# A change to a kernel

A Trainium2 kernel in raw Bass. Each change is traced through the code before it is run; then its result is given, and at the end why.

## The inputs

From the reference program:

~~~python
D_MODEL = 1024
BATCH = 1
SEQ = 256
DEPTH = 2
PLE_DIM = 256
GRID_W = 64
NA_HEADS = 8
NA_HEAD_DIM = 64
NA_ROWS = 8
NA_COLS = 16
NA_BAND = 2 * NA_COLS
NA_NCB = GRID_W // NA_COLS
NA_WIDTH = NA_HEADS * NA_HEAD_DIM
MLA_HEADS = 8
MLA_NOPE = 64
MLA_ROPE = 32
MLA_V = 64
MLA_Q_LORA = 768
MLA_KV_LORA = 256
MLA_WIDTH = MLA_HEADS * MLA_V
ROPE_THETA = 10000.0
Q_BLOCK = 128
N_IN = 3 * NA_WIDTH + MLA_Q_LORA + MLA_KV_LORA + MLA_ROPE + 2 * D_MODEL
D_FF = 2816
N_EXPERTS = 8
TOP_K = 2
D_FF_EXPERT = 3584
N_DENSE = (DEPTH + 1) // 2
N_MOE = DEPTH // 2
DEEPNORM_ALPHA = (2 * DEPTH) ** 0.25
DEEPNORM_BETA = (8 * DEPTH) ** -0.25
LN_EPS = 1e-5
RMS_EPS = 1e-6
MASK_VALUE = -1e30
DEPTH_2 = 1
HEAD_DIM = 64
N_HEADS_A = 4
N_HEADS_C = 4
N_HEADS_D = 4
CONV_CH = 4 * HEAD_DIM
CONV_K = 3
MIX_WIDTH = (N_HEADS_A + N_HEADS_C + N_HEADS_D) * HEAD_DIM + CONV_CH
N_GROUPS = MIX_WIDTH // HEAD_DIM
BLOCK = 128
CMP_LEN = 32
CMP_STRIDE = 16
CMP_HIDDEN = 256
SEL_BLOCK = 64
N_SELECT = 16
def setup_inputs(seed=0):
    out = dict(first_inputs(seed))
    for name, value in second_inputs(seed + 1).items():
        if name != "x":
            out[name + "_2"] = value
    return out
def setup_inputs(seed=0):
    import zlib
    import numpy as np
    out = dict(_drawn_inputs(seed))
    spreads = {}
    factors = {'b_gate': 8.0,
     'q_norm_g': 8.0,
     'w_uq': 2.714,
     'kv_norm_g': 8.0,
     'na_rpb': 8.0,
     'moe_b_router': 3.648,
     'b_gate_2': 8.0,
     'g_q_nsa_2': 8.0,
     'g_k_cmp_2': 8.0,
     'g_k_slc_2': 8.0,
     'g_k_win_2': 8.0,
     'pe_k_cmp_2': 7.783,
     'g_q_dil_2': 8.0,
     'g_k_dil_2': 8.0,
     'g_out_2': 3.729,
     'g_ffn_2': 4.663}
    for name, (base, spread) in spreads.items():
        noise = np.random.default_rng([zlib.crc32(name.encode()), seed]).standard_normal(out[name].shape)
        drawn = base * np.exp(spread * noise) if base else spread * noise
        out[name] = jnp.asarray(drawn.astype(out[name].dtype))
    for name, factor in factors.items():
        out[name] = (out[name] * factor).astype(out[name].dtype)
    return out
~~~

## The kernel

This version passes the check below. Parts that the changes do not touch are left out, as marked.

~~~python
from contextlib import ExitStack
import numpy as np
import concourse.bass as bass
from concourse import mybir
from concourse.alu_op_type import AluOpType as ALU
F32 = mybir.dt.float32
F32R = mybir.dt.float32r
I32 = mybir.dt.int32
U32 = mybir.dt.uint32
ACT = mybir.ActivationFunctionType
AX_X = mybir.AxisListType.X
P = 128
SEQ = 256
QT = SEQ // P
D = 1024
DT = D // P
# ... lines 17 to 61 left out
SLOTS, SLOT = 7, 4096
RING = SLOTS - 2
# ... lines 64 to 93 left out
SHORTS = 6
# ... lines 95 to 112 left out
    out, at = {}, 0
# ... lines 114 to 176 left out
def build(nc, t):
    with ExitStack() as ctx:
        base_of = {}
        def sb(name, shape, dt=F32):
            base_of[name] = -(-nc.sbuf_base // 32) * 32
            return ctx.enter_context(nc.sbuf_tensor(name, shape, dt))
        def parts(name, of, shape, first=0):
            return nc.alloc_sbuf_tensor_at(name, shape, F32R, offset=base_of[of] + 4 * first)
        def sem(name):
            return ctx.enter_context(nc.semaphore(name))
        ring = sb("weight_ring", [P, SLOTS, SLOT])
# ... lines 188 to 211 left out
        def tiles(ap, n):
            return ap.rearrange("p (t s) -> p t s", t=n)
        def const(name):
            return consts[:, slice(*CONST_AT[name])]
        def param(name):
            return params[:, slice(*PARAM_AT[name])]
        ring_lo = [parts(f"weights_rest{i}", "weight_ring", [P, SLOT], SLOT * i) for i in range(SLOTS)]
# ... lines 219 to 225 left out
        merged_parts = [parts("merged_short", "arena_mla", [P, DT, SEQ]), parts("merged_rest", "arena_mla", [P, DT, SEQ], 2048)]
        gates = [work, z]
        q_nope, q_rope, k_nope, k_rope = cut(arena_mla, [NOPE_TILES * SEQ, ROPE_TILES * SEQ, NOPE_TILES * SEQ, SEQ])
        q_nope, q_rope, k_nope = tiles(q_nope, NOPE_TILES), tiles(q_rope, ROPE_TILES), tiles(k_nope, NOPE_TILES)
        o_na, o_mla = [tiles(a, 4) for a in cut(arena_o, [1024, 1024])]
        na_bias = arena_bias[:, :].rearrange("p (h j c) -> p h j c", h=NA_H, j=BIAS_ROWS)
# ... lines 232 to 237 stand in the diff
        ff_silu = arena_mla[:, 2048:3072].rearrange("p (b s) -> p b s", b=2)
        assert base_of["arena_o"] == base_of["work"] + 5 * 4 * DT * SEQ
        ff_x_both = parts("ffn_in_both", "work", [P, 6, DT * SEQ])[:, 0:6:5, :]
        ff_up = std[:, :, :].rearrange("p t s -> p (t s)")
        ff_x = [tiles(ff_x_both[:, i, :], DT) for i in range(2)]
        ff_h = [parts("ffn_hidden_short", "arena_mla", [P, 4, 2, SEQ]), parts("ffn_hidden_rest", "probs", [P, 4, 2, SEQ])]
        assert base_of["probsT"] == base_of["probs"] + 4 * QT * 2 * SEQ
        ff_w = [parts(f"ffn_weights_short{b}", "arena_gate", [P, 2048], 2048 * (1 - b)) for b in range(2)]
        x_tok = arena_bias[:, 0:2048].rearrange("p (t d) -> p t d", t=QT)
        GROUP_W = 4 * CAP
        x_hi = parts("tokens_short", "arena_mla", [P, DT, CAP])
        x_lo = parts("tokens_rest", "arena_mla", [P, DT, CAP], DT * CAP)
        h_hi = parts("hidden_short", "arena_gate", [P, 2, 4, CAP])
        h_lo = parts("hidden_rest", "arena_gate", [P, 2, 4, CAP], 2 * GROUP_W)
# ... lines 252 to 255 left out
        shorts = [parts(f"expert_short{i}", of, [P, 2048], first) for i, (of, first) in enumerate(
# ... lines 257 to 306 left out
        act_ps = [ctx.enter_context(nc.psum_tensor(f"act_ps{i}", [P, 512], F32)) for i in range(2)]
# ... lines 308 to 320 left out
        act_tile_ready, act_tile_done = sem("act_tile_ready"), sem("act_tile_done")
# ... lines 322 to 345 left out
        scores_ready, max_ready, exp_done = sem("scores_ready"), sem("max_ready"), sem("exp_done")
        probs_ready, probsT_ready, probsT_copied = sem("probs_ready"), sem("probsT_ready"), sem("probsT_copied")
        pv_ready, out_copied = sem("pv_ready"), sem("out_copied")
        routed, exp_gap, sel_ready, overflow_ready = sem("routed"), sem("exp_gap"), sem("sel_ready"), sem("overflow_ready")
        moe_here = [sem(f"moe_here{i}") for i in range(SLOTS)]
# ... lines 351 to 357 stand in the diff
        heads_short, heads_split = sem("heads_short"), sem("heads_split")
        heads_w_short, heads_w_split = sem("heads_w_short"), sem("heads_w_split")
        last_y, last_scattered, turn_added = [sem(f"last_y{i}") for i in range(2)], sem("last_scattered"), sem("turn_added")
        y_weighed, place_moved = sem("y_weighed"), sem("place_moved")
        moe_x_short, moe_x_ready = sem("moe_x_short"), sem("moe_x_ready")
# ... lines 363 to 473 left out
        for at, (dmas, what) in enumerate(plan):
# ... lines 475 to 566 left out
        layer_pairs, hybrid_pairs = layer_jobs // 2, hybrid_jobs // 2
        block = ctx.enter_context(nc.Block())
        @block.sync
        def _(sp):
# ... lines 571 to 579 left out
            def load_experts(turn):
# ... lines 581 to 587 left out
                def rest(e):
# ... lines 589 to 628 left out
        def _(pool):
            def load_bias(l):
                pool.dma_start(arena_bias[:, :], t["na_rpb"][l]).then_inc(bias_loaded, 16)
            def mask_bias(l):
                pool.wait_ge(bias_loaded, 16 * (l + 1))
                mask = const("na_mask").unsqueeze(1).to_broadcast([P, BIAS_ROWS, GRID_W])
                for h in range(NA_H):
                    nc.gpsimd.tensor_tensor(na_bias[:, h], na_bias[:, h], mask, ALU.add).then_inc(bias_masked, 1)
# ... lines 637 to 676 left out
            pool.wait_ge(act_tile_done, x_tok_at)
# ... lines 678 to 683 left out
            pool.dma_start(first_rows[0:CAP, :], rows_in[0:CAP, :]).then_inc(first_rows_here, 16)
# ... lines 685 to 698 left out
            pool.wait_ge(act_tile_done, tiles_before[first_in2][0] + 2)
# ... lines 700 to 706 left out
            pool.wait_ge(act_tile_done, conv_inputs - 1)
# ... lines 708 to 717 left out
            pool.wait_ge(act_tile_done, conv_inputs)
            nc.gpsimd.tensor_tensor(grp[:, 2:4, :], conv, cvb, ALU.mult).then_inc(conv_done, 1)
        @block.tensor
        def _(pe):
# ... lines 722 to 728 left out
            def act_bank():
                i = n.a
                n.a += 1
                if i >= 2:
                    pe.wait_ge(act_tile_done, i - 1)
                return act_ps[i % 2]
# ... lines 735 to 748 left out
            def feature_tiles(what, w, rhs, tile=P, after=None):
                for j in range(w.shape[2] // tile):
                    out = act_bank() if what == "A" else dve_bank()
                    m = product(out[0:tile, 0:SEQ], cols(w, j * tile, (j + 1) * tile), rhs, after=after if j == 0 else None)
                    m.then_inc(act_tile_ready if what == "A" else dve_tile_ready, 1)
# ... lines 754 to 757 left out
            def norm_sum(matrix, src, after=None):
                product(act_bank()[:, 0:SEQ], [matrix] * len(src), src, after=after).then_inc(act_tile_ready, 1)
# ... lines 760 to 770 left out
            def attention(first, pairs, fill, turns=None):
                def scores(p):
# ... lines 773 to 785 left out
                    for i in range(QT):
                        tok = slice(i * P, (i + 1) * P)
                        for j, bank in zip(two, score_ps):
                            if j["rope"]:
                                q, k = j["rope"]
                                m = nc.tensor.matmul(bank[:, i * SEQ:(i + 1) * SEQ], q[:, tok], k, start=False, stop=True,
                                                     skip_group_check=True)
# ... lines 793 to 812 left out
                def values(p):
# ... lines 814 to 818 left out
                    for i in range(tiles_k):
                        skip = i * P if two[0]["causal"] else 0
                        for b, j in enumerate(two):
                            m = nc.tensor.matmul(out_ps[j["at"], p % 2 * SEQ + skip:(p % 2 + 1) * SEQ], j["v"][i], probsT[0:ks, b, i, 0:SEQ - skip],
                                                 start=i == 0, stop=two[0]["causal"] or i == tiles_k - 1, skip_group_check=skip > 0)
                    m.then_inc(pv_ready, 1)
                for p in range(pairs + 2 if turns else 0):
# ... lines 826 to 832 left out
                    if p <= pairs:
                        fill(p)
                for p in range(0 if turns else pairs + 1):
# ... lines 836 to 841 left out
                    fill(p)
                    if p:
                        values(first + p - 1)
            def split_product(out, w, at, x_parts, first_k=0):
                short, rest = w
                steps = short.shape[1]
                for k in range(steps):
                    for i, (a, x_part) in enumerate(((short, 0), (short, 1), (rest, 0))):
# ... lines 850 to 855 stand in the diff
                    turned_residual(b, alpha_ident)
            def turned_residual(b, ident):
                for j in range(4):
                    nc.tensor.matmul(acc_ps[b][:, j * P:(j + 1) * P], x[:, b % 2 * 4 + j, b // 2 * P:(b // 2 + 1) * P],
                                     ident, start=j == 0, stop=False, skip_group_check=True)
            def merged_rows(l, after):
                for u in range(4):
                    block, c, _ = layer_units(l)[u]
                    pe.wait_ge(*layer_unit_split(l, u))
                    short, rest = tiles(ff_w[u % 2][:, :], 4), tiles(ring_lo[block % RING][:, c * 2048:(c + 1) * 2048], 4)
                    for i in range(QT):
                        for k in range(4):
                            if u < 2 and i == 0:
                                pe.wait_ge(*after(4 * c + k))
                            for p, (a, w) in enumerate(((0, short), (1, short), (0, rest))):
                                m = nc.tensor.matmul(acc_ps[2 * i + u // 2][:, :], merged_parts[a][:, 4 * c + k, i * P:(i + 1) * P], w[:, k, :],
                                                     start=False, stop=(c == 1 and k == 3 and p == 2), skip_group_check=True)
# ... lines 873 to 876 left out
            def ple_rows(l, after, beside=None):
                for i in range(4, 8):
                    block, c, _ = layer_units(l)[i]
                    pe.wait_ge(*layer_unit_split(l, i))
                    short, rest = tiles(ff_w[i % 2][:, :], 4), tiles(ring_lo[block % RING][:, c * 2048:(c + 1) * 2048], 4)
                    if c == 0:
                        banks = [act_bank(), act_bank()]
                    for r, bank in enumerate(banks):
# ... lines 885 to 890 left out
                        if c:
                            m.then_inc(act_tile_ready, 1)
# ... lines 893 to 897 left out
            def turn_x(l):
                for i in range(QT):
                    for half in range(2):
# ... lines 901 to 903 left out
                        m.then_inc(act_tile_ready, 1)
            def half_terms(bank, w, at, k):
                short, rest = w
# ... lines 907 to 909 left out
                m = nc.tensor.matmul(tiles(bank[:, :], 2), short[:, k, at], both, start=k == 0, stop=True,
                                     skip_group_check=k > 0)
# ... lines 912 to 914 left out
            def first_gate_tiles(w, after):
# ... lines 916 to 918 left out
                for k in range(DT):
                    pe.wait_ge(*after(k))
                    for j, bank in enumerate(banks):
                        m = half_terms(bank, w, slice(j * P, (j + 1) * P), k)
                        if k == DT - 1:
                            m.then_inc(act_tile_ready, 1)
            def swiglu(f_tiles, after):
                units = ffn_units(f_tiles, n)
                for u, (kind, block, c, pair, _) in enumerate(units):
                    pe.wait_ge(ffn_w_split, n.unit + u + 1)
                    half = slice(c * 2048, (c + 1) * 2048)
                    short, rest = ff_w[u % 2][:, :], ring_lo[block % RING][:, half]
                    if kind == "w2":
                        pe.wait_ge(ffn_h_ready, n.pair + pair + 1)
                        short, rest = tiles(short, 2), tiles(rest, 2)
                        for b in range(4):
                            r, half = slice(b // 2 * P, (b // 2 + 1) * P), slice(b % 2 * 512, (b % 2 + 1) * 512)
                            for k in range(2):
                                for i, (w, h) in enumerate(((short, 0), (short, 1), (rest, 0))):
                                    m = nc.tensor.matmul(acc_ps[b][:, :], ff_h[h][:, pair % 4, k, r], w[:, k, half],
                                                         start=(pair == k == i == 0 and not after), stop=(2 * pair + k == f_tiles - 1 and i == 2),
                                                         skip_group_check=True)
# ... lines 941 to 944 left out
                    else:
                        short, rest = tiles(short, DT), tiles(rest, DT)
# ... lines 947 to 950 left out
                        for j in range(2):
# ... lines 952 to 955 left out
                            m.then_inc(act_tile_ready if kind == "w1" else dve_tile_ready, 1)
# ... lines 957 to 959 left out
            def experts(turn):
# ... lines 961 to 966 left out
                def up(it, kind, g, c):
# ... lines 968 to 975 left out
                    short, rest = tiles(shorts[u % SHORTS][:, :], 4), tiles(ring_lo[slot][:, half], 4)
# ... lines 977 to 987 left out
                def down(it, g, c):
# ... lines 989 to 995 left out
                    short, rest = tiles(shorts[u % SHORTS][:, :], 2), tiles(ring_lo[slot][:, half], 2)
# ... lines 997 to 1029 left out
                else:
                    pe.wait_ge(first_rows_here, 16)
                    tokens(0, first_rows)
                    pe.wait_ge(act_tile_done, n.a)
# ... lines 1034 to 1050 left out
                for columns in range(2):
                    done = 0
                    for c in range(2):
# ... lines 1054 to 1057 left out
                        short, rest = tiles(shorts[u % SHORTS][:, :], 2), tiles(ring_lo[slot][:, half], 2)
# ... lines 1059 to 1077 left out
            for l in range(LAYERS):
# ... lines 1079 to 1090 left out
                for i in range(-LAT_UNITS if l else 0, 0):
                    w = in_weights(i)
                    for j in range(2):
                        split_product(dve_bank()[:, 0:SEQ], w, slice(j * P, (j + 1) * P), in_x).then_inc(dve_tile_ready, 1)
                if l:
                    n.block += 2
                for i in range(4):
                    w = in_weights(i)
                    for j in range(2):
                        bank = act_bank() if i < 2 else dve_bank()
                        split_product(bank[:, 0:SEQ], w, slice(j * P, (j + 1) * P), in_x)\
                            .then_inc(act_tile_ready if i < 2 else dve_tile_ready, 1)
# ... lines 1103 to 1111 left out
                for c in range(2):
                    short, rest = in_weights(4 + c)
                    for i in range(QT):
# ... lines 1115 to 1118 left out
                        if c:
                            m.then_inc(act_tile_ready, 1)
# ... lines 1121 to 1125 left out
                for i in (6, 7, 8):
                    w = in_weights(i)
                    for j in range(2):
                        split_product(act_bank()[:, 0:SEQ], w, slice(j * P, (j + 1) * P), lat_x).then_inc(act_tile_ready, 1)
                w = in_weights(9)
                n.block += 3
                for j in range(NOPE_TILES):
                    split_product(dve_bank()[:, 0:SEQ], w, slice(j * P, (j + 1) * P), lat_x, first_k=QLT).then_inc(dve_tile_ready, 1)
                pe.wait_ge(act_tile_done, queries_turned)
                nc.tensor.matmul(dve_bank()[:, :], const("turn"), q_rope, start=True, stop=True).then_inc(dve_tile_ready, 1)
                for i in range(QT):
                    bank = act_bank()
                    for k in range(KVLT):
                        for p, (a, part) in enumerate(((w[0], 0), (w[0], 1), (w[1], 0))):
                            m = nc.tensor.matmul(bank[:, :], lat_x[part][:, QLT + k, i * P:(i + 1) * P], a[:, k, D // 2:D],
                                                 start=(k == p == 0), stop=(k == KVLT - 1 and p == 2))
                    m.then_inc(act_tile_ready, 1)
# ... lines 1143 to 1145 left out
                def heads_tiles(o, j0, j1):
                    for j in range(j0, j1):
                        product(dve_bank()[:, 0:SEQ], cols(heads_w[-1], j * P, (j + 1) * P), k_tiles(o, 4)).then_inc(dve_tile_ready, 1)
                def beside_pair(p):
# ... lines 1150 to 1156 stand in the diff
                        pe.wait_ge(out_copied, layer_pairs * l + NA_H // 2)
                        heads_tiles(o_na, 0, 1)
                        pe.wait_ge(probsT_copied, layer_jobs * (l + 1))
                        heads_tiles(o_na, 1, 2)
                assert layer_turn_ps[l][1] is dve_ps[(n.d + 1) % 2]
                attention(layer_pairs * l, layer_pairs, beside_pair, layer_turn_ps[l])
# ... lines 1163 to 1166 left out
                for j in range(DT):
                    bank, at = dve_bank(), slice(j * P, (j + 1) * P)
                    for k in range(4):
                        if j == 0 and k % 2 == 0:
                            pe.wait_ge(heads_w_split, 2 * l + k // 2 + 1)
                        short = tiles(in_w[k // 2][:, :], 2)[:, k % 2, at]
                        for i, (w, o) in enumerate(((short, 0), (short, 1), (heads_rest[:, k, at], 0))):
# ... lines 1174 to 1180 left out
                def embedding(j0, j1):
                    for j in range(j0, j1):
                        half = slice(j // 2 * 512, (j // 2 + 1) * 512)
                        product(act_bank()[:, :], token_tiles(p_l, j % 2, 2), [w_ple[:, k, half] for k in range(2)])\
                            .then_inc(act_tile_ready, 1)
# ... lines 1186 to 1189 left out
                if l == 0:
# ... lines 1191 to 1193 left out
                    pe.wait_ge(act_tile_done, n.a)
# ... lines 1195 to 1206 left out
                        nc.tensor.matmul(bank[:, 0:8], const("before"), sel[:, 0, 0:EXPERTS], start=True, stop=True)
# ... lines 1208 to 1223 left out
            def two_tiles(bank, lhs, ready, after=None):
                for j in range(2):
                    m = product(bank[:, j * SEQ:(j + 1) * SEQ], [a[:, j * P:(j + 1) * P] for a in lhs], zs, after=None if j else after)
                m.then_inc(ready, 1)
            def token_major(rhs, width):
# ... lines 1229 to 1231 left out
                m.then_inc(act_tile_ready, 1)
            def head_mean_of(squares, count, ready=None):
                bank = act_bank()
                if ready:
                    pe.wait_ge(*ready)
                nc.tensor.matmul(bank[:, 0:count], const("head_mean"), squares, start=True, stop=True)\
                    .then_inc(act_tile_ready, 1)
# ... lines 1239 to 1247 left out
            def split_tiles(u):
# ... lines 1249 to 1251 left out
                m.then_inc(act_tile_ready, 1)
            def split_rows(u):
# ... lines 1254 to 1259 left out
                m.then_inc(act_tile_ready, 1)
# ... lines 1261 to 1263 left out
            product(act_bank()[:, 0:SEQ], two_columns("kca"), zs).then_inc(act_tile_ready, 1)
# ... lines 1265 to 1269 left out
            def stick_scores():
                pe.wait_ge(act_tile_done, conv_inputs - 3)
# ... lines 1272 to 1302 left out
            def compress():
# ... lines 1304 to 1306 left out
                for k in range(16):
                    if k == STICK_FILL:
                        yield
                    for at, bank, win, w in zip(hid_at, banks, (win_k, win_v), (w_k, w_v)):
                        m = nc.tensor.matmul(bank[at, 0:CMP_HID], win[:, k, :], w[:, k, :], start=k == 0, stop=k == 15)
                        if k == 15:
                            m.then_inc(act_tile_ready, 1)
            def turn_hidden():
                pe.wait_ge(act_tile_done, n.a)
                for at in hid_at:
# ... lines 1317 to 1320 left out
                    m.then_inc(act_tile_ready, 1)
            def compressed():
                w2_k, w2_v = [tiles(a, 2) for a in cut(arena_bias[:, CONST2_N:CONST2_N + 6 * HD], [4 * HD, 2 * HD])]
                pe.wait_ge(act_tile_done, n.a)
                bank = act_bank()
                product(bank[:, 0:N_CMP], k_tiles(w2_k, 2), [hid[:, i, :] for i in range(2)])
                product(bank[0:N_CMP, HD:2 * HD], [hid[:, 2 + i, :] for i in range(2)], k_tiles(w2_v, 2)).then_inc(act_tile_ready, 1)
            mix_w = []
            def mix(group, js):
# ... lines 1330 to 1333 left out
                for j in js:
                    for i in range(2):
# ... lines 1336 to 1338 left out
                        m = nc.tensor.matmul(mix_ps[j // 2][:, j % 2 * SEQ:(j % 2 + 1) * SEQ], mix_w[j // 4][:, k, j % 4 * P:(j % 4 + 1) * P],
                                             work[:, k, :], start=first and i == 0 and j % 2 == 0, stop=last and i == 1,
                                             skip_group_check=True)
                    if last and j % 2:
                        m.then_inc(mix_ready, 1)
            def split_mix(group, js, u):
# ... lines 1345 to 1348 left out
                short, rest = tiles(mix_w_parts[u], 4), tiles(ring_lo[block % RING][:, c * 2048:(c + 1) * 2048], 4)
                for j in js:
                    for i in range(2):
                        for p, (w, part) in enumerate(((short, 0), (short, 1), (rest, 0))):
                            m = nc.tensor.matmul(mix_ps[j // 2][:, j % 2 * SEQ:(j % 2 + 1) * SEQ],
                                                 w[:, 2 * group + i - 4 * c, j % 4 * P:(j % 4 + 1) * P], mix_x[group][part][:, i, :],
                                                 start=first and i == p == 0 and j % 2 == 0, stop=last and i == 1 and p == 2,
                                                 skip_group_check=True)
# ... lines 1357 to 1408 left out
        def _(act):
            n = Counts()
            def ready():
                i = n.a
                n.a += 1
                act.wait_ge(act_tile_ready, i + 1)
                return act_ps[i % 2]
            def read(out, func, rows=slice(0, P), width=SEQ, **kw):
                bank = ready()
                nc.scalar.activation(out, bank[rows, 0:width], func, **kw).then_inc(act_tile_done, 1)
# ... lines 1419 to 1422 left out
            def inverse_root_of_sum(two, scale, eps, done):
                read(two[:, 0, :], ACT.Ln, bias=const(eps), scale=scale)
                act.wait_ge(act_tile_done, n.a)
# ... lines 1426 to 1433 left out
            def normed_x(l, which, j, banks):
# ... lines 1435 to 1437 left out
                nc.scalar.activation(x[:, j, :], banks[j // 2][:, j % 2 * SEQ:(j % 2 + 1) * SEQ], ACT.Identity,
                                     bias=param(f"ln{which}_b")[:, at], scale=param(f"ln{which}_g")[:, at]).then_inc(x_ready, 1)
            def inverse_root(out, **kw):
                read(out, ACT.Ln, bias=const("rms_eps")[kw.get("rows", slice(0, P)), :], **kw)
            def attention(first, pairs, fill, between=None, turns=None):
                def exp(a):
                    j = jobs[a]
                    act.wait_ge(max_ready, a + 1)
                    if j["kind"] == "mla" and a >= 2:
                        act.wait_ge(probsT_ready, a - 1)
                    for i in range(QT):
                        ks = width_of(j, i)
                        src = (score_ps[a % 2][:, i * SEQ:(i + 1) * SEQ] if j["kind"] == "mla"
                               else probs[:, a % 2, i, 0:ks])
                        m = nc.scalar.activation(probs[:, a % 2, i, 0:ks], src, ACT.Exp, bias=neg_max[:, a % 2, i:i + 1],
                                                 scale=j["slope"] or 1.0, accum_out=sums[:, a % 2, i:i + 1])
                    m.then_inc(exp_done, 1)
                def copy(a):
                    j = jobs[a]
                    act.wait_ge(probsT_ready, a + 1)
                    if a >= 2:
                        act.wait_ge(pv_ready, a // 2)
                    ks, width = min(P, j["keys"]), sum(SEEN) if j["causal"] else len(j["v"]) * SEQ
                    nc.scalar.activation(probsT[0:ks, a % 2, :, :].rearrange("p t s -> p (t s)")[:, 0:width],
                                         (turns[a % 2] if turns else turn_ps)[0:ks, 0:width], ACT.Copy).then_inc(probsT_copied, 1)
                for p in range(pairs + 1):
                    at = 2 * (first + p)
                    if p:
                        copy(at - 2)
                        if between:
                            between(p, 0)
                        copy(at - 1)
                        if between:
                            between(p, 1)
                    if p < pairs:
                        exp(at)
                        exp(at + 1)
                        fill(p)
            def swiglu(units, clear=False):
                for kind, _, _, pair, _ in units:
# ... lines 1478 to 1480 left out
                    act.wait_ge(act_tile_done, n.a)
# ... lines 1482 to 1501 left out
            def experts(turn):
                base = EXPERTS * turn
                def silu(it, g):
                    act.wait_ge(moe_unit_done, it * UNITS + (moe_unit_of("w1", g, 1) + 1))
                    nc.scalar.activation(moe_h[0:CAP, :], act_ps[0][0:CAP, 0:GROUP_W], ACT.Silu).then_inc(moe_silu_done, 1)
# ... lines 1507 to 1510 left out
                def one(it, e, last):
                    nc.scalar.activation(silu_table[:, 0:1], const("one"), ACT.Silu)
                    for u in range(UNITS):
# ... lines 1514 to 1536 left out
                        ahead = u + SHORTS
# ... lines 1538 to 1565 left out
            for l in range(LAYERS):
# ... lines 1567 to 1571 left out
                for j in range(4):
                    read(q_na[:, j, :], ACT.Copy, scale=HD ** -0.5)
# ... lines 1574 to 1585 left out
                for i in range(QT):
                    read(v_na[:, i, :], ACT.Copy, width=512)
                in_short(7)
                for i in range(ROPE_TILES):
                    read(q_rope[:, i, :], ACT.Copy, scale=MLA_QK ** -0.5)
                in_short(8)
                for j in range(NOPE_TILES):
                    read(q_nope[:, j, :], ACT.Copy, scale=MLA_QK ** -0.5)
                    if j % 2:
                        in_short(9 + j // 2)
                for i in range(QT):
                    read(v_mla[:, i, :], ACT.Copy, width=512)
# ... lines 1598 to 1604 stand in the diff
                            if s % 2 == 0:
                                act.wait_ge(*weights_landed(block))
                            nc.scalar.activation(tiles(in_w[p % 2][:, :], DT)[:, :, at], tiles(ring[:, block % RING, half], DT)[:, :, at],
                                                 ACT.Copy).then_inc(gate_w_short, 1)
                attention(layer_pairs * l, layer_pairs, gate_tiles, turns=layer_turn_ps[l])
                act.wait_ge(act_tile_done, n.a)
                for g in gates:
# ... lines 1612 to 1625 left out
                act.wait_ge(pv_ready, layer_pairs * (l + 1))
# ... lines 1627 to 1629 left out
                def embedding(*js):
                    for j in js:
                        read(embedded[j % 2][:, j // 2 * 512:(j // 2 + 1) * 512], ACT.Copy, width=512)
# ... lines 1633 to 1653 left out
                else:
# ... lines 1655 to 1659 left out
                    act.wait_ge(act_tile_done, n.a)
# ... lines 1661 to 1695 left out
            def rooted(a, done):
                act.wait_ge(act_tile_done, n.a)
# ... lines 1698 to 1723 left out
            def stick_logs(pair):
# ... lines 1725 to 1732 left out
                nc.scalar.activation(to, to, ACT.Ln, bias=const("one")).then_inc(stick_log, 1)
# ... lines 1734 to 1746 left out
            def side(p):
# ... lines 1748 to 1751 left out
                elif p == 1:
                    act.wait_ge(act_tile_done, n.a)
# ... lines 1754 to 1764 left out
                elif p == 3:
# ... lines 1766 to 1768 left out
                    nc.scalar.activation(gu[:, :, 2:2 + SEQ], tiles(bank[:, :], 2), ACT.Copy).then_inc(act_tile_done, 1)
# ... lines 1770 to 1776 left out
                elif p == 5:
# ... lines 1778 to 1782 left out
                    nc.scalar.activation(v_cmp[0:N_CMP, :], bank[0:N_CMP, HD:2 * HD], ACT.Copy).then_inc(act_tile_done, 1)
                    act.wait_ge(act_tile_done, n.a)
# ... lines 1785 to 1795 left out
                elif p == 7:
                    act.wait_ge(out_copied, LAYERS * layer_pairs + 6)
# ... lines 1798 to 1805 left out
            act.wait_ge(out_copied, LAYERS * layer_pairs + hybrid_pairs)
# ... lines 1807 to 1828 left out
        def _(dve):
            n = Counts()
            V = nc.vector
            def ready():
                i = n.d
                n.d += 1
                dve.wait_ge(dve_tile_ready, i + 1)
                return dve_ps[i % 2]
# ... lines 1837 to 1840 left out
            def copy(out, rows=slice(0, P), width=SEQ):
                V.tensor_copy(out, ready()[rows, 0:width]).then_inc(dve_tile_done, 1)
# ... lines 1843 to 1854 left out
            def second_norm(l, summed, order=range(4)):
                for i, b in enumerate(order):
                    dve.wait_ge(*summed(i))
                    V.tensor_tensor(row_part(b), row_part(b), acc_ps[b][:, :], ALU.add).then_inc(z_ready, 1)
# ... lines 1859 to 1898 left out
            def attention(first, pairs, between=None, fill=None, ahead=None, lag=1):
# ... lines 1900 to 1910 left out
                        step(V.tensor_tensor(probs[:, b, :, 0:ks], src[:, :, 0:ks], j["bias"], ALU.add))
# ... lines 1912 to 1914 left out
                            m = V.tensor_tensor_reduce(probs[:, b, i, 0:SEEN[i]], src[:, i, 0:SEEN[i]], j["bias"][:, i, 0:SEEN[i]],
                                                       1.0, MASKED, ALU.add, ALU.max, rinv[:, b, i:i + 1])
# ... lines 1917 to 1941 left out
                        step(V.tensor_tensor(rinv[:, b, :], rinv[:, b, :], j["gate"], ALU.mult))
# ... lines 1943 to 1970 left out
            a_tiles = [0]
            def act_ready():
                i = a_tiles[0]
                a_tiles[0] += 1
                dve.wait_ge(act_tile_ready, i + 1)
                return act_ps[i % 2]
            def act_tiles(k):
                a_tiles[0] += k
                dve.wait_ge(act_tile_done, a_tiles[0])
# ... lines 1980 to 1990 left out
            def in_rest(l, i):
                block, c, _ = in_units(l)[i]
                width = QLT * 256 if i in (6, 7, 8) else 2048
                half = slice(c * 2048, c * 2048 + width)
                dve.wait_ge(lat_w_short, (6 + LAT_UNITS) * l + i - 5)
                V.tensor_tensor(ring_lo[block % RING][:, half], ring[:, block % RING, half], in_w[i % 2][:, 0:width], ALU.subtract)\
                    .then_inc(in_w_split, 1)
# ... lines 1998 to 2003 left out
            def gate_rest(l, p):
                block, c, _ = in_units(l)[FIRST_GATE + p]
                dve.wait_ge(gate_w_short, 12 * l + 2 * (p - 1))
                half = slice(c * 2048, (c + 1) * 2048)
                V.tensor_tensor(ring_lo[block % RING][:, half], ring[:, block % RING, half], in_w[p % 2][:, :], ALU.subtract)\
                    .then_inc(in_w_split, 1)
# ... lines 2010 to 2035 left out
            def swiglu(units):
                w_first = [sem_value for kind, _, _, pair, (_, sem_value) in units if kind == "w2" and pair == 0][0]
                for u, (kind, _, _, pair, _) in enumerate(units):
                    h = ff_silu[:, pair % 2, :]
                    if kind == "w1":
                        if n.pair >= 2:
                            dve.wait_ge(ffn_h_ready, n.pair - 1)
                        for j in range(2):
                            bank = act_ready()
                            V.tensor_reduce(h[:, j * SEQ:(j + 1) * SEQ], halves_of(bank), AX_X, ALU.add).then_inc(act_tile_done, 1)
                    elif kind == "w3":
                        if n.pair >= 1:
                            dve.wait_ge(ffn_h_full, n.pair)
                        for j in range(2):
                            bank = ready()
                            V.tensor_reduce(ff_up[:, j * SEQ:(j + 1) * SEQ], halves_of(bank), AX_X, ALU.add).then_inc(dve_tile_done, 1)
# ... lines 2052 to 2056 left out
                    if kind == "w3":
                        if pair >= 4:
                            dve.wait_ge(down_used, w_first + pair - 4)
                        short, rest = [a[:, pair % 4].rearrange("p f s -> p (f s)") for a in ff_h]
                        dve.wait_ge(ffn_h_full, n.pair)
                        V.tensor_copy(short, h).then_inc(ffn_h_short, 1)
                        dve.wait_ge(ffn_h_short, n.pair)
                        V.tensor_tensor(rest, h, short, ALU.subtract).then_inc(ffn_h_ready, 1)
# ... lines 2065 to 2069 left out
            def router():
                bank = ready()
                V.tensor_tensor(logits, tiles(bank[:, 0:16], QT),
                                param("router_b").unsqueeze(1).to_broadcast([P, QT, 8]), ALU.add).then_inc(dve_tile_done, 1)
# ... lines 2074 to 2087 left out
                V.tensor_tensor(sel[:, :, :], onehot[:, 0], onehot[:, 1], ALU.add).then_inc(sel_ready, 1)
# ... lines 2089 to 2113 left out
            def experts(turn):
# ... lines 2115 to 2124 left out
                def last_rows(it, u):
# ... lines 2126 to 2133 left out
                    if u in ROWS_SUMMED:
# ... lines 2135 to 2137 left out
                        V.scalar_tensor_tensor(own, x_rows, g[:, i:i + 1], own, ALU.mult, ALU.add).then_inc(y_weighed, 1)
# ... lines 2139 to 2141 left out
                def one(it, last):
                    for u in range(UNITS):
# ... lines 2144 to 2153 left out
                        ahead = u + SHORTS
# ... lines 2155 to 2165 left out
            for l in range(LAYERS):
                if l:
                    for j in range(DT + 1):
                        if j < DT:
                            dve.wait_ge(x_ready, DT * (2 * l - 1) + j + 1)
                            V.tensor_copy(in_x[0][:, j, :], x[:, j, :]).then_inc(in_x_short, 1)
# ... lines 2172 to 2177 left out
                for j in range(QLT + KVLT):
# ... lines 2179 to 2184 left out
                    elif j == 1:
                        for half in range(2):
                            dve.wait_ge(x_here[half], 16)
                        V.tensor_copy(in_x[0][:, :, :], x[:, :, :]).then_inc(in_x_short, 1)
                    elif j == 3:
                        dve.wait_ge(in_x_short, 1)
                        V.tensor_tensor(in_x[1][:, :, :], x[:, :, :], in_x[0][:, :, :], ALU.subtract).then_inc(in_x_split, 1)
# ... lines 2192 to 2202 left out
                act_tiles(4 + 2)
                dve.wait_ge(lat_root_ready, 2 * l + 2)
                for j in range(QLT + KVLT):
                    if j < QLT:
                        g, r = param("q_norm_g")[:, l * QLT + j:l * QLT + j + 1], std[:, 1, :]
                    else:
                        g, r = param("kv_norm_g")[:, l * KVLT + j - QLT:l * KVLT + j - QLT + 1], tmp[:, 1, :]
# ... lines 2210 to 2212 left out
                in_rest(l, 6)
                dve.wait_ge(lat_short_ready, l + 1)
                V.tensor_tensor(lat_x[1][:, :, :], lat[:, :, :], lat_x[0][:, :, :], ALU.subtract).then_inc(latents_ready, 1)
                for i in (7, 8, 9):
                    in_rest(l, i)
                for j in range(NOPE_TILES):
                    copy(k_nope[:, j, :])
                in_rest(l, 10)
                act_tiles(QT + ROPE_TILES + NOPE_TILES)
                cos, sin = [const(name).unsqueeze(1).to_broadcast([P, ROPE_TILES, SEQ]) for name in ("cos", "sin")]
                V.tensor_tensor(tmp[:, :, :], tiles(ready()[:, :], ROPE_TILES), sin, ALU.mult)
                step(V.tensor_tensor(q_rope, q_rope, cos, ALU.mult))
                V.tensor_tensor(q_rope, q_rope, tmp[:, :, :], ALU.add).then_inc(dve_tile_done, 1)
                dve.wait_ge(dve_tile_done, n.d)
                V.tensor_tensor(tmp[:, 0, :], ready()[:, 0:SEQ], const("sin"), ALU.mult)
# ... lines 2228 to 2235 stand in the diff
                    half = slice(c * 2048, (c + 1) * 2048)
                    dve.wait_ge(heads_w_short, 2 * l + c + 1)
                    V.tensor_tensor(ring_lo[block % RING][:, half], ring[:, block % RING, half], in_w[c][:, :], ALU.subtract)\
                        .then_inc(heads_w_split, 1)
                for j in range(DT):
                    V.tensor_tensor(merged[:, j, :], ready()[:, 0:SEQ], gates[0][:, j, :], ALU.mult).then_inc(dve_tile_done, 1)
                    if j == 1:
                        output(layer_pairs * (l + 1) - 1)
                        dve.wait_ge(out_copied, layer_pairs * (l + 1))
# ... lines 2245 to 2264 left out
                for j in range(DT):
                    step(V.tensor_tensor(tmp[:, j % 2, :], ready()[:, 0:SEQ], gates[1][:, j, :], ALU.mult))
                    V.tensor_tensor(merged[:, j, :], merged[:, j, :], tmp[:, j % 2, :], ALU.add).then_inc(dve_tile_done, 1)
# ... lines 2268 to 2277 left out
                def token_gates():
# ... lines 2279 to 2283 left out
                    gate = by_k(route[:, 4:8])
# ... lines 2285 to 2328 left out
                else:
# ... lines 2330 to 2332 left out
                    with dve.If(more > 0):
                        for turn in range(1, PASSES):
                            dve.wait_ge(y_summed, QT * turn)
                            for i, b in enumerate(PUT_ORDER):
                                dve.wait_ge(last_scattered, 4 * (turn - 1) + i + 1)
                                V.tensor_tensor(z[:, 2 * b:2 * b + 2, :], z[:, 2 * b:2 * b + 2, :], tiles(acc_ps[b][:, :], 2),
                                                ALU.add).then_inc(turn_added, 1)
                            dve.wait_ge(turn_added, 4 * turn)
                            V.tensor_scalar(last_place, last_place, -float(CAP), None, ALU.add).then_inc(place_moved, 1)
# ... lines 2342 to 2350 left out
            for j in range(DT):
# ... lines 2352 to 2354 left out
                V.tensor_scalar(x[:, j, :], (dve_ps + job_ps[0:2])[j // 2][:, j % 2 * SEQ:(j % 2 + 1) * SEQ], param("ln2_g")[:, at],
                                param("ln2_b")[:, at], ALU.mult, ALU.add).then_inc(x_ready, 1)
# ... lines 2357 to 2362 left out
            V.tensor_copy(in_x[0][:, :, :], z[:, :, :]).then_inc(in2_x_short, 1)
            dve.wait_ge(in2_x_short, 1)
            V.tensor_tensor(in_x[1][:, :, :], z[:, :, :], in_x[0][:, :, :], ALU.subtract).then_inc(in2_x_split, 1)
# ... lines 2366 to 2389 left out
            by_gain(kk[:, 0, :], bank[:, 0:SEQ], param("g_k_direct"), sq_kk).then_inc(dve_tile_done, 1)
# ... lines 2391 to 2403 left out
            def stick_soft_of(pair):
                dve.wait_ge(stick_log, pair + 1)
                at, to = [a[:, 2 * pair:2 * pair + 2, :] for a in (stick_z, stick_work)]
                V.scalar_tensor_tensor(to, at, 0.0, to, ALU.max, ALU.add).then_inc(stick_soft, 1)
# ... lines 2408 to 2423 left out
            def split_group(i, group):
                short, rest = mix_x[group]
                normed = work[:, 2 * group:2 * group + 2, :]
                dve.wait_ge(group_normed, 2 * (i + 1))
                V.tensor_copy(short[:, :, :], normed).then_inc(mix_x_short, 1)
                dve.wait_ge(mix_x_short, i + 1)
                V.tensor_tensor(rest[:, :, :], normed, short[:, :, :], ALU.subtract).then_inc(mix_x_split, 1)
# ... lines 2431 to 2444 left out
            def ahead(p):
                if p == 7:
                    norm_group(1, GROUP_STICK)
            def side(p):
# ... lines 2449 to 2455 left out
                elif p == 2:
# ... lines 2457 to 2459 left out
                    by_gain(qkd[:, 2:4, :], qkd[:, 2:4, :], param("g_k_dil"), sq_qkd[:, 2:4, :]).then_inc(heads_normed, 1)
# ... lines 2461 to 2467 left out
                elif p == 5:
                    dve.wait_ge(head_roots_ready, 4)
                    by_gain(k_cmp, k_cmp, param("g_k_cmp"), sq_cmp).then_inc(heads_normed, 1)
# ... lines 2471 to 2514 left out
def lay_out(inputs):
# ... lines 2516 to 2523 left out
    parts = {
# ... lines 2525 to 2571 left out
~~~

## The check

Each version is built for the chip and then run in the instruction-level simulator with its race detector on. The run must end, and the outputs must be finite and agree with the reference within bounds. A version can fail by a data race, a semaphore race, a deadlock, NaN or inf, wrong values, a read of memory that it has not written, or a refusal by the build. The simulator fills memory that was never written with NaN and refuses most reads of bytes that still belong to an earlier tile.

## Change 1, to the kernel above

~~~diff
--- before.py
+++ after.py
@@ -232,6 +232,7 @@
         lat, merged = work, work
         k_unturned = z[:, 0, :]
         in_x = [parts(name, "weight_ring", [P, DT, SEQ], SLOT * RING + 2048 * i) for i, name in enumerate(("layer_in_short", "layer_in_rest"))]
+        in_x_both = parts("layer_in_both", "weight_ring", [P, 2, DT * SEQ], SLOT * RING)
         lat_x = [parts("latents_short", "arena_o", [P, DT, SEQ]), parts("latents_rest", "probs", [P, DT, SEQ])]
         o_x = [parts("heads_short", "probs", [P, 4, SEQ]), parts("heads_rest", "probs", [P, 4, SEQ], 4 * SEQ)]
         in_w = [parts(f"layer_weights_short{b}", "weight_ring", [P, 2048], SLOT * (RING + 1) + 2048 * b) for b in range(2)]
@@ -351,7 +352,7 @@
         rows_clear, rows_cleared, rows_known, rows_sent = (
             sem("rows_clear"), sem("rows_cleared"), sem("rows_known"), sem("rows_sent"))
         x_rows_here, x_rows_turned = sem("x_rows_here"), sem("x_rows_turned")
-        first_rows_here = sem("first_rows_here")
+        first_rows_here, gate_begun = sem("first_rows_here"), sem("gate_begun")
         y_stored, y_picked, y_summed = sem("y_stored"), sem("y_picked"), sem("y_summed")
         put_picked, put_turned, put_ready = sem("put_picked"), sem("put_turned"), sem("put_ready")
         last_columns = sem("last_columns")
@@ -850,6 +851,16 @@
                         m = nc.tensor.matmul(out, a[:, k, at], x_parts[x_part][:, first_k + k, :], start=(k == i == 0),
                                              stop=(k == steps - 1 and i == 2))
                 return m
+            def both_parts(bank, w, at):
+                short, rest = w
+                for k in range(DT):
+                    if k:
+                        nc.tensor.matmul(bank[:, 0:SEQ], rest[:, k, at], in_x[0][:, k, :], start=False, stop=True, skip_group_check=True)
+                    m = nc.tensor.matmul(tiles(bank[:, :], 2), short[:, k, at], in_x_both[:, :, k * SEQ:(k + 1) * SEQ], start=k == 0,
+                                         stop=True, skip_group_check=k > 0)
+                    if k == 0:
+                        nc.tensor.matmul(bank[:, 0:SEQ], rest[:, k, at], in_x[0][:, k, :], start=False, stop=True, skip_group_check=True)
+                return m
             def residual_rows(l):
                 pe.wait_ge(alpha_ready, l + 1)
                 for b in range(4):
@@ -1150,7 +1161,7 @@
                     if p < layer_pairs:
                         w = in_weights(FIRST_GATE + p)
                         for j in range(2):
-                            split_product(act_bank()[:, 0:SEQ], w, slice(j * P, (j + 1) * P), in_x).then_inc(act_tile_ready, 1)
+                            both_parts(act_bank(), w, slice(j * P, (j + 1) * P)).then_inc(act_tile_ready, 1)
                         n.block += p % 2
                     else:
                         heads_w.append(weights(4, D))
@@ -1598,7 +1609,9 @@
                 in_short(11)
                 def gate_tiles(p):
                     for s in (2 * p, 2 * p + 1):
-                        read(gates[s // DT][:, s % DT, :], ACT.Identity, bias=param("b_gate")[:, l * 16 + s:l * 16 + s + 1])
+                        bank = ready()
+                        nc.scalar.activation(gates[s // DT][:, s % DT, :], bank[:, 0:SEQ], ACT.Identity,
+                                             bias=param("b_gate")[:, l * 16 + s:l * 16 + s + 1]).then_inc(gate_begun, 1)
                         if p + 2 < layer_pairs:
                             block, c, _ = in_units(l)[FIRST_GATE + p + 2]
                             half, at = slice(c * 2048, (c + 1) * 2048), slice(s % 2 * P, (s % 2 + 1) * P)
@@ -2228,8 +2241,23 @@
                 step(V.tensor_tensor(tmp[:, 1, :], k_unturned, const("cos"), ALU.mult))
                 V.tensor_tensor(k_rope, tmp[:, 1, :], tmp[:, 0, :], ALU.add).then_inc(dve_tile_done, 1)
                 dve.wait_ge(dve_tile_done, n.d)
-                attention(layer_pairs * l, layer_pairs, fill=lambda p: in_rest(l, 11) if p == 0 else gate_rest(l, p + 1) if p < layer_pairs - 1 else None, lag=2)
-                act_tiles(QT + 2 * DT)
+                first_gate = a_tiles[0] + QT
+                def gate_sum(s):
+                    dve.wait_ge(gate_begun, 2 * DT * l + s + 1)
+                    gate = gates[s // DT][:, s % DT, :]
+                    V.tensor_tensor(gate, gate, act_ps[(first_gate + s) % 2][:, SEQ:2 * SEQ], ALU.add).then_inc(act_tile_done, 1)
+                def beside_pair(p):
+                    if p == 0:
+                        in_rest(l, 11)
+                    elif p < layer_pairs - 1:
+                        gate_rest(l, p + 1)
+                    gate_sum(2 * p)
+                def in_front_of_pair(p):
+                    if p:
+                        gate_sum(2 * p - 1)
+                attention(layer_pairs * l, layer_pairs, fill=beside_pair, ahead=in_front_of_pair, lag=2)
+                gate_sum(2 * layer_pairs - 1)
+                a_tiles[0] += QT + 2 * DT
                 dve.wait_ge(merge_gates_ready, 2 * l + 1)
                 def heads_rest(c):
                     block = ple_block_at[l] - 3
~~~

### Trace

1. The diff, hunk by hunk.
- Hunk 1: new alias `in_x_both`, F32R, shape [P, 2, DT*SEQ], at element `SLOT * RING` of `weight_ring`.
- Hunk 2: new semaphore `gate_begun`.
- Hunk 3: new PE helper `both_parts`; writes both halves of an `act_ps` bank, reads `in_x[0]`, `in_x_both`, `short`, `rest`.
- Hunk 4: gate tiles use `both_parts(act_bank(), ...)`, still incrementing `act_tile_ready`.
- Hunk 5: ScalarE's gate read increments `gate_begun` instead of `act_tile_done`.
- Hunk 6: VectorE `gate_sum(s)` adds the bank's columns 256:512 into the gate and increments `act_tile_done`; `act_tiles(QT + 2 * DT)` becomes a bare counter update, which removes `dve.wait_ge(act_tile_done, a_tiles[0])`.

2. The alias. `SLOT * RING` = 20480. `in_x[0]` starts at 20480 and `in_x[1]` at 22528, each 8 × 256 = 2048 elements. `in_x_both` spans 20480 to 24576, exactly both, ending where `in_w[0]` begins (`SLOT * (RING + 1)` = 24576). `in_x_both[:, :, k*256:(k+1)*256]` gives tile k of short and of rest. The bytes are written by `V.tensor_copy(in_x[0]...)` and `V.tensor_tensor(in_x[1]...)`, both F32R views, and the same bytes were read by PE at this point before the change. No instruction writes under the name `layer_in_both`. The simulator's refusal is stated for bytes of an earlier tile; these are fixed-address tensors with no tile lifetime. The kernel already writes `in_w` and `ring_lo` over `ring` bytes by address. The Trainium skill does not say how a second name is treated; by address the data is written. No space is added.

3. PSUM accumulation in `both_parts`. Output `tiles(bank[:, :], 2)` is 2 × 256 = 512 fp32, one bank. k = 0: the wide matmul has `start=True`; the Trainium skill, PSUM — Partial Sum Buffer, states that this clears the written-bits of the bank and sets them on the columns written, here all 512. The following rest matmul has `start=False` and adds onto columns 0:256. k = 1 to 7: rest first, then the wide one, all adding. Columns 0:256 hold short·x_short + rest·x_short, and columns 256:512 hold short·x_rest: the three terms of `split_product`. At k = 7 the last matmul issued is `m`, which carries `act_tile_ready`; matmuls complete in program order, so the increment covers the group.

4. Counts. `2 * DT` = 16 gate tiles, two per pair, so `layer_pairs` = 8. `gate_begun` gains 16 a layer; `gate_sum` waits for 16l + s + 1, from one engine in order. With `fill` called for p = 0 to 7 and `ahead` for p = 1 to 7, `beside_pair` gives s = 0, 2, ..., 14, `in_front_of_pair` gives 1, 3, ..., 13, and the trailing call gives 15: each once. The range over which VectorE's `attention` calls them (lines 1900 to 1970) is left out. The old lambda's p == 0 branch and `p < layer_pairs - 1` fit that range.

5. Bank parity. After `act_tiles(QT + ROPE_TILES + NOPE_TILES)` the count covers v_na, q_rope and q_nope. The QT tiles of `v_mla` follow, so G = `first_gate` is the index of gate tile 0, and `act_ps[(G + s) % 2]` is the bank ScalarE's `ready()` returned.

6. Is `act_tile_done` now raised by two engines at once? `gate_sum(0)` waits on `gate_begun` ≥ 1, raised by the ScalarE activation issued after the `v_mla` reads on a strict FIFO queue, so VectorE's first increment follows ScalarE's value G. Values G+1 to G+16 come from VectorE in order s = 0, 1, 2, .... After the gates, ScalarE runs `act.wait_ge(act_tile_done, n.a)` with n.a = G+16 before any further increment. One source at a time.

7. Bank sharing. ScalarE reads columns 0:256, then VectorE reads 256:512 after `gate_begun`: serial. PE rewrites the bank for tile s+2 after `act_tile_done` ≥ G+s+1, raised by `gate_sum(s)`, which follows both reads. ScalarE reads tile s+2 only after that write. `gate_sum` has one PSUM input and one SBUF input, legal. The SBUF gate is written by ScalarE, updated behind `gate_begun`, and read by ScalarE again after the wait for G+16.

8. Is there a cycle? PE's `fill(p)` needs `gate_sum(2p-2)` for tile 2p and `gate_sum(2p-1)` for tile 2p+1.
- p = 0: tiles 0 and 1 wait on the `v_mla` reads only. ScalarE: exp(0), exp(1), tiles 0 and 1. VectorE: maxima of pair 0, then `gate_sum(0)` in the fill. ScalarE's activation for tile 0 needs PE's `fill(0)`, which needs `in_weights(FIRST_GATE)`; `in_rest(l, 10)` precedes attention, and `in_rest(l, 11)` precedes `gate_sum(0)` within the fill.
- p = 1: VectorE runs `gate_sum(1)` ahead of pair 1; it needs ScalarE's tile 1, issued in ScalarE's trip 0. PE's `fill(1)` needs sums 0 and 1, both issued before VectorE's pair-1 work. `gate_rest(l, 2)` in `fill(1)` waits `gate_w_short` ≥ 2, raised in ScalarE's trip 0.
- p = 4: `gate_sum(8)` needs ScalarE's tile 8, after copies of pair 3 and exps of pair 4, which need VectorE work of pairs 3 and 4. Whether the pair-3 normalisation is issued before `fill(4)` depends on the left-out lines; the name `lag` and the old fill position do not decide it.
- p = 7: `gate_sum(14)` in the fill, `gate_sum(15)` after `attention`. PE's `beside_pair(8)` uses `dve_bank()`, not `act_bank()`, and waits `out_copied` of the NA pairs and `probsT_copied`. ScalarE's copies of trip 8 precede its wait for G+16. No printed line forms a cycle.

9. The removed wait and weight reuse. The dropped `act_tile_done` wait ordered VectorE after the gate tiles; VectorE now waits `gate_begun` for all 16, then `merge_gates_ready`. ScalarE overwrites `in_w[p % 2]` columns `at` after `ready()` for tile s, so after PE's last read of those columns; that order came from `act_tile_ready` and is unchanged. `gate_rest` overwrites `ring_lo` after `gate_w_short`, also unchanged. `n.a` on ScalarE still advances through `ready()`.

10. Weighing. Values, banks, counts and semaphore sources close on printed lines. What remains open is a cycle through the left-out VectorE and PE attention loops, and the treatment of the alias. The riskiest new access is VectorE's read of `act_ps[(first_gate + s) % 2]`, closed by `dve.wait_ge(gate_begun, 2 * DT * l + s + 1)` before it and `pe.wait_ge(act_tile_done, i - 1)` after it. The version is expected to pass.

Verdict before the run: it passes the check (chance of passing: 70 in 100).

### Result

The version read memory that it had not written, or went out of bounds.

~~~text
RuntimeError: Attempt to read data for sbuf tensor layer_in_both_60 (id: 35) accessed memory that's potentially conflicting with
  - layer_in_short_58 (line 184, 
~~~

## Trying a fix

The message says that a read through `layer_in_both` (id 35) meets bytes recorded for `layer_in_short`; its text is cut after that name. Only the wide matmul of `both_parts` reads `in_x_both`. The bytes are written as `in_x[0]` and `in_x[1]`, which hunk 1 leaves as tensors of their own at elements 20480 and 22528, each 2048 long. `in_x_both` covers 20480 to 24576, so the addresses agree and only the tensor differs. Step 2 took agreement by address as enough. `layer_in_rest` would likely be refused next. A repair that keeps the wide matmul must give that matmul's read and the last writers of both halves one tensor. Deriving `in_x` from `in_x_both`, as `ff_x` is derived from `ff_x_both`, does this in one place and keeps every use of `in_x` as it stands.

~~~diff
--- before.py
+++ after.py
@@ -232,6 +232,6 @@
         lat, merged = work, work
         k_unturned = z[:, 0, :]
-        in_x = [parts(name, "weight_ring", [P, DT, SEQ], SLOT * RING + 2048 * i) for i, name in enumerate(("layer_in_short", "layer_in_rest"))]
         in_x_both = parts("layer_in_both", "weight_ring", [P, 2, DT * SEQ], SLOT * RING)
+        in_x = [tiles(in_x_both[:, i, :], DT) for i in range(2)]
         lat_x = [parts("latents_short", "arena_o", [P, DT, SEQ]), parts("latents_rest", "probs", [P, DT, SEQ])]
         o_x = [parts("heads_short", "probs", [P, 4, SEQ]), parts("heads_rest", "probs", [P, 4, SEQ], 4 * SEQ)]
~~~

Both halves are now written and read as `layer_in_both`, at the same addresses, with the same shape and dtype, so the refusal goes and no space is added. `in_x` becomes a pair of views; a left-out line that needs a tensor object there would fail to build, but `ff_x` already has this form. The first fault may hide one in the new order of `gate_sum` and the left-out attention loops. Counts and bank parity close, so passing is likely. Chance of passing: 80 in 100.

The patched version passed the check.

The run confirms that one tensor for both halves satisfies the check, and with it the whole change, though no run tested the `gate_sum` hunks alone. The patch quiets the check while the program does the same as before: addresses, accesses and waits are unchanged. It gives up nothing. That `layer_in_rest` would be refused next stays untested. The patched version was not run on a chip.

## Why change 1 failed

The rule comes from the message and the check's description: the simulator refuses most reads through one tensor of bytes that still belong to another, fixed-address tensors included. Before the change these lines were safe because VectorE wrote both halves through `in_x` and `split_product` read them through the same two tensors.

By the code, only the checker objects. The alias covers the same bytes with the same F32R type, and TensorE's earlier `split_product` matmuls had already read them through `in_x`. On a chip: not run.

The trace in hindsight. Step 2 found the deciding fact, "No instruction writes under the name `layer_in_both`", then dismissed it: "these are fixed-address tensors with no tile lifetime". It assumed without checking that the refusal spares tensors made by `alloc_sbuf_tensor_at`.

Its precedent was the wrong kind. `in_w` and `ring_lo` are written under their own name before being read under it, as in `V.tensor_tensor(ring_lo[block % RING][:, half], ring[...], ...)`. The new alias is read without such a write.

The printed code showed the pattern for this very read: `ff_x = [tiles(ff_x_both[:, i, :], DT) for i in range(2)]` derives both parts from the joint tensor.

Step 10 listed the alias as open but ranked the PSUM read as the riskiest access, although the alias read is met on every schedule. The offsets of step 2 and the counts of steps 4 to 6 hold, and the patched version, which keeps those addresses and counts, passed the check.

To carry over. When a change adds a second tensor name over bytes that are already in use, check that the bytes of each read through that name were last written under it; matching addresses do not satisfy this simulator. A joint view of two parts passes when the parts are slices of the joint tensor.
